# A change to a kernel

A Trainium2 kernel in raw Bass for eight cores. Each change is traced through the code before it is run; then its result is given, and at the end why.

## The inputs

From the reference program:

~~~python
D_MODEL = 1024
BATCH = 1
SEQ = 2048
DEPTH = 1
D_MIX = D_MODEL
D_CONV = D_MIX // 2
CONV_KERNEL = 31
D_GLA_V = D_MIX - D_CONV
D_GLA_K = D_GLA_V // 2
GLA_HEADS = 4
HEAD_K = D_GLA_K // GLA_HEADS
HEAD_V = D_GLA_V // GLA_HEADS
GATE_RANK = 16
GATE_TAU = 16.0
CHUNK = 64
D_FF = ((8 * D_MODEL + 3 * 256 - 1) // (3 * 256)) * 256
D_IN = 2 * D_CONV + 2 * D_GLA_K + 2 * D_GLA_V + GATE_RANK
EPS = 1e-6
kernel_name = "hybrid_conv_gla_adaln_block"
_drawn_inputs = setup_inputs
def setup_inputs(seed: int = 0) -> dict:
    key = jax.random.key(seed)
    ks = jax.random.split(key, 20)
    f32 = jnp.float32
    def nrm(k, shape, scale):
        return jax.random.normal(k, shape, f32) * scale
    return {
        "x": nrm(ks[0], (BATCH, SEQ, D_MODEL), 1.0),
        "c": nrm(ks[1], (BATCH, D_MODEL), 1.0),
        "w_ada": nrm(ks[2], (DEPTH, D_MODEL, 6 * D_MODEL), D_MODEL ** -0.5),
        "b_ada": nrm(ks[3], (DEPTH, 6 * D_MODEL), 0.02),
        "g_mix": 1.0 + nrm(ks[4], (DEPTH, D_MODEL), 0.02),
        "w_in": nrm(ks[5], (DEPTH, D_MODEL, D_IN), D_MODEL ** -0.5),
        "conv_w": nrm(ks[6], (DEPTH, CONV_KERNEL, D_CONV), CONV_KERNEL ** -0.5),
        "conv_b": nrm(ks[7], (DEPTH, D_CONV), 0.02),
        "ln_g": 1.0 + nrm(ks[8], (DEPTH, D_CONV), 0.02),
        "ln_b": nrm(ks[9], (DEPTH, D_CONV), 0.02),
        "w_a2": nrm(ks[10], (DEPTH, GATE_RANK, D_GLA_K), GATE_RANK ** -0.5),
        "b_a2": nrm(ks[11], (DEPTH, D_GLA_K), 0.02),
        "gla_norm_g": 1.0 + nrm(ks[12], (DEPTH, HEAD_V), 0.02),
        "w_out": nrm(ks[13], (DEPTH, D_MIX, D_MODEL), D_MIX ** -0.5),
        "g_ffn": 1.0 + nrm(ks[14], (DEPTH, D_MODEL), 0.02),
        "w_ffn_in": nrm(ks[15], (DEPTH, D_MODEL, 2 * D_FF), D_MODEL ** -0.5),
        "w_ffn_out": nrm(ks[16], (DEPTH, D_FF, D_MODEL), D_FF ** -0.5),
        "w_ada_final": nrm(ks[17], (D_MODEL, 2 * D_MODEL), D_MODEL ** -0.5),
        "b_ada_final": nrm(ks[18], (2 * D_MODEL,), 0.02),
        "g_final": 1.0 + nrm(ks[19], (D_MODEL,), 0.02),
    }
def setup_inputs(seed=0):
    import zlib
    import numpy as np
    out = dict(_drawn_inputs(seed))
    spreads = {}
    factors = {'g_mix': 4.868,
     'conv_b': 48.919,
     'ln_g': 64.0,
     'ln_b': 64.0,
     'b_a2': 8.0,
     'gla_norm_g': 8.0,
     'g_ffn': 15.584,
     'g_final': 9.499,
     'b_ada_final': 3.147}
    for name, (base, spread) in spreads.items():
        noise = np.random.default_rng([zlib.crc32(name.encode()), seed]).standard_normal(out[name].shape)
        drawn = base * np.exp(spread * noise) if base else spread * noise
        out[name] = __import__('jax').numpy.asarray(drawn.astype(out[name].dtype))
    for name, factor in factors.items():
        out[name] = (out[name] * factor).astype(out[name].dtype)
    return out
~~~

## The kernel

This version passes the check below. Parts that the changes do not touch are left out, as marked.

~~~python
from contextlib import ExitStack
import numpy as np
import concourse.bass as bass
from concourse import mybir
ALU = mybir.AluOpType
ACT = mybir.ActivationFunctionType
F32 = mybir.dt.float32
F32R = mybir.dt.float32r
U8 = mybir.dt.uint8
CORES = 8
P = 128
# ... lines 12 to 18 stand in the diff
TAPS, DC = 31, 512
HALO = TAPS - 1
TH = HALO + OWN
KD = D // P
CT = DC // P
RANK, DK = 16, 256
KT = DK // P
HV, DV = 512, 128
HEADS = HV // DV
HEAD_K = DK // HEADS
DF = 2816
FT = DF // P
PT = (T - OWN) // P
KA = RANK + DK
A = KT * NCH
W = 1024
RAW = 5
SPLIT = 6
# ... lines 37 to 39 left out
L = range(len(LEVELS))
# ... lines 41 to 44 left out
FIRST = (["a", "k0", "k1", "q0", "q1"] + [f"{s}{j}" for j in range(CT) for s in ("cg", "cv")]
         + [f"v{i}" for i in range(4)])
EARLIER = [n for i in range(PT + 1) for n in [f"xt{i}"] * (i < PT) + [f"xn{i - 1}"] * (i > 0)]
GATES = [f"og{j}" for j in range(CT)]
# ... lines 49 to 55 left out
USED += GATES[LAG:] + WOUT
for _f in range(FT + 1):
    USED += ([f"ga{_f}", f"up{_f}"] if _f < FT else []) + ([f"dn{_f - 1}"] if _f else [])
# ... lines 59 to 68 stand in the diff
         + [(PLACE[f"xn{i}"] + RAW, s) for i in sorted(BESIDE_TILE) for s in BESIDE_TILE[i]]
         + [(PLACE["ga0"], s) for s in BESIDE_OUT]
         + [(PLACE[f"dn{f}"] + 3 + RAW, s) for f in sorted(BESIDE_FFN) for s in BESIDE_FFN[f]])
SUMS = [s for _, s in FREED]
# ... lines 73 to 82 stand in the diff
        ("ln_g", CT), ("ln_b", CT), ("gla_g", 1)]
COL, NCOL = {}, 0
for _name, _n in VECS:
    COL[_name] = NCOL
    NCOL += _n
class Line:
    def __init__(self, sem, names):
        self.sem, self.names, self.next = sem, list(names), 0
        self.at = {n: i + 1 for i, n in enumerate(self.names)}
    def done(self, instruction, name):
        assert self.names[self.next] == name, (self.names[self.next], name)
        self.next = (self.next + 1) % len(self.names)
        instruction.then_inc(self.sem, 1)
    def wait(self, engine, name, unit=0):
        value = unit * len(self.names) + self.at[name]
        if value > 0:
            engine.wait_ge(self.sem, value)
def build_program():
# ... lines 101 to 131 left out
    with ExitStack() as ctx:
        def sem(name):
            return ctx.enter_context(nc.semaphore(name))
# ... lines 135 to 137 left out
        class Region:
# ... lines 139 to 143 left out
            def restart(self, at=0):
                self.next = self.base + at
                return self
            def put(self, name, shape, dtype=F32):
                size = int(np.prod(shape)) * (1 if dtype == U8 else 4)
                t = nc.alloc_sbuf_tensor_at(name, [P, *shape], dtype, offset=base + self.next)
                self.next += (size + 31) // 32 * 32
                assert self.next <= self.limit, (name, self.next, self.limit)
                return t
# ... lines 153 to 163 left out
        e_ssq = r.put("e_ssq", [PT])
# ... lines 165 to 168 left out
        raw = Region(RAW * W * 4).put("raw", [RAW, W])
        hi = Region(SPLIT * W * 4).put("hi", [SPLIT, W], F32R)
        lo = Region(SPLIT * W * 4).put("lo", [SPLIT, W], F32R)
# ... lines 172 to 175 left out
        mt = r_wkh.restart().put("mt", [KD, DK])
# ... lines 177 to 186 left out
        cb = r_xo.put("cb", [KA])
# ... lines 188 to 200 left out
        sq = r_wka.restart().put("sq", [D])
# ... lines 202 to 209 left out
        pacc = r_ada.put("pacc", [D])
        r_lq = Region(28 * 1024)
        lev = r_lq.put("lev", [len(LEVELS), A * C])
# ... lines 213 to 218 left out
        for n in "ab":
            u4.append(r_lq.put(f"u4{n}", [PARTS, TH - 2]))
            cw.append(r_lq.put(f"cw{n}", [PARTS * GROUPS, STEP]))
        wv = r_lq.restart().put("wv_sb", [KD, HV])
# ... lines 223 to 229 stand in the diff
        r_g = Region(6 * A * C * 4)
        g_la = r_g.put("g_la", [A * C])
        g_cum = r_g.put("g_cum", [A * C])
        g_q = r_g.put("g_q", [A * C])
# ... lines 234 to 239 stand in the diff
        r_sv = Region(2 * 4096)
        st = r_sv.put("st", [NCH, HEADS, C])
        vn = r_sv.put("vn", [NCH, HV])
# ... lines 243 to 250 left out
        later = r_kn.restart().put("later_sb", [P])
        upto = r_kn.put("upto_sb", [P])
        r_u = Region(CT * (TH + 1 + OWN) * 4)
# ... lines 254 to 260 stand in the diff
        la_lo = r_m.restart().put("la_lo", [2, DK], F32R)
        sog = r_m.restart().put("sog", [CT, OWN])
        r_s = Region(2 * OWN * 4)
# ... lines 264 to 268 left out
        bank = [ctx.enter_context(nc.psum_tensor(f"bank{b}", [P, NM], F32)) for b in range(8)]
        m_bank = [bank[4 + k // 2][:, k % 2 * DK:(k % 2 + 1) * DK] for k in range(KD)]
        out_bank = [[bank[4 + 2 * n + h] for h in range(2)] for n in range(NCH)]
        def vec(name, j=0):
            return vecs[:, COL[name] + j:COL[name] + j + 1]
# ... lines 274 to 279 left out
        def chunk(n):
            return slice(n * C, (n + 1) * C)
# ... lines 282 to 284 left out
        loaded = [sem(f"loaded{s}") for s in range(RAW)]
# ... lines 286 to 289 left out
        rows_out = [sem(f"rows_out{j}") for j in range(CT)]
# ... lines 291 to 295 left out
        mask_a = Line(sem("mask_a"), [f"{l}" for l in range(len(LEVELS) + 1)])
# ... lines 297 to 300 left out
        gain_v = Line(sem("gain_v"), ["sc1", "gain1"] + [f"sh1-{b}" for b in range(KD // 2)] + ["sh_bc", "cb", "sh2", "sc2", "gain2"])
        xn_a = Line(sem("xn_a"), [f"sq{q}" for q in range(4)] + ["ln", "rstd"])
# ... lines 303 to 305 left out
        h_a = Line(sem("h_a"), [f"hi{k}" for k in range(KD)])
        wk_a = Line(sem("wk_a"), [f"hi{k}" for k in range(KD)])
        wk_v = Line(sem("wk_v"), [f"lo{k}" for k in range(KD)])
        cb_p = Line(sem("cb_p"), ["cb"])
# ... lines 310 to 313 left out
        og_a = Line(sem("og_a"), GATES)
        conv_p = Line(sem("conv_p"), [f"c{j}" for j in range(CT)])
        conv_a = Line(sem("conv_a"), [f"c{j}" for j in range(CT)])
        gl_p = Line(sem("gl_p"), ["z", "kn"] + [f"lev{l}" for l in L] + ["diag0", "diag1"])
        gl_a = Line(sem("gl_a"), ["abs", "exp", "ln", "qb0", "qb1", "ecum"] + [f"kdec{a}" for a in range(A)]
                    + ["lexp0", "lexp1", "kn"])
        gl_v = Line(sem("gl_v"), ["min", "la"] + [f"cum{a}" for a in range(A)]
# ... lines 321 to 324 left out
        ep_t, ep_z, ep_r = (sem(f"ep_{n}") for n in ("turned", "gate", "sums"))
        e_sq = Line(sem("e_sq"), ["sq", "ln", "rstd"])
        e_g = Line(sem("e_g"), ["abs", "exp", "ln"])
# ... lines 328 to 333 left out
        ada_v = Line(sem("ada_v"), [f"{m}{k}" for m, k in SUMS])
        sum_p = Line(sem("sum_p"), ["sh2", "sc2"] + [f"{m}-{h}" for m in LATE[2:] for h in range(2)])
        row_v = Line(sem("row_v"), [f"gt1-{h}" for h in range(2)]
# ... lines 337 to 339 left out
        ln_v = Line(sem("ln_v"), ["c01", "c23", "sum"] + [f"d{j}" for j in range(CT)] + ["q01", "q23", "squares"]
                    + [f"{s}{j}" for s in ("n", "lo") for j in range(CT)])
        ln_a = Line(sem("ln_a"), [f"q{j}" for j in range(CT)] + ["ln", "rstd"]
# ... lines 343 to 351 stand in the diff
        x1_v = Line(sem("x1_v"), [f"{s}{q}" for q in QUARTERS for s in ("m", "x")])
        x1_a = Line(sem("x1_a"), [f"{s}{n}" for n in range(NCH) for s in ("sq0", "part", "sq1", "ln", "rstd", "diag")])
# ... lines 354 to 357 left out
        h2_a = Line(sem("h2_a"), [f"hi{k}" for k in range(KD)])
        ff_a = Line(sem("ff_a"), ["silu", "hi"])
# ... lines 360 to 366 left out
        x2_a = Line(sem("x2_a"), [f"{s}{n}" for n in range(NCH) for s in ("sq0", "part", "sq1", "ln", "rstd")])
# ... lines 368 to 372 left out
        def accumulated(engine, line, quarter, last):
            if quarter == QUARTERS[-1]:
                through(engine, last)
            else:
                line.wait(engine, quarter)
# ... lines 378 to 381 left out
        def _(sp):
            def stream(name):
# ... lines 384 to 386 left out
                sp.dma_start(raw[:, n % RAW], source(name)).then_inc(loaded[n % RAW], 16)
            def matrices(s):
                m, k = SUMS[s]
                if s >= 2:
                    before = SUMS[s - 2]
                    ada_v.wait(sp, f"{before[0]}{before[1]}")
                sp.dma_start(ada[:, s % 2], d_ada[2 + LATE.index(m), k]).then_inc(ada_in[s % 2], 16)
# ... lines 394 to 446 left out
            for name, n, columns in (("0", 0, slice(0, D)), ("10", 1, half(0)), ("11", 1, half(1))):
                out_v.wait(sp, name)
                sp.dma_start(d_out[chunk(n), columns], e_out[:, n, columns]).then_inc(out_done, 16)
            sp.wait_ge(out_done, 16 * 3)
        @block.gpsimd
        def _(pool):
# ... lines 453 to 458 left out
            for k in range(1, KD, 2):
                h2_a.wait(pool, f"hi{k}")
# ... lines 461 to 466 left out
        def _(act):
            def first_part(name):
                n = PLACE[name]
                act.wait_ge(loaded[n % RAW], 16 * (n // RAW + 1))
                if n >= SPLIT:
                    through(act, STREAM[n - SPLIT])
                act.activation(hi[:, n % SPLIT], raw[:, n % RAW], ACT.Copy).then_inc(split_hi, 1)
            def earlier_rstd(i, part):
# ... lines 475 to 486 stand in the diff
                    e_sq.wait(act, "ln", i)
                    e_sq.done(act.activation(e_rstd[:, i:i + 1], e_rstd[:, i:i + 1], ACT.Exp, scale=-0.5), "rstd")
            def own_first_part(k):
                gain_v.wait(act, f"sh1-{k // 2}")
# ... lines 491 to 502 left out
            xn_a.wait(act, "ln")
# ... lines 504 to 516 left out
            def fold(k0, k1):
                for k in range(k0, k1):
                    gain_v.wait(act, "gain1")
                    act.wait_ge(wka_in, 16)
                    wk_a.done(act.activation(wk_hi[:, k], wka[:, k], ACT.Copy, scale=mods["gain1"][:, k:k + 1]), f"hi{k}")
            def own_gate():
                gl_p.wait(act, "z")
# ... lines 524 to 542 left out
            def own_levels(part):
                ls = slice(0, 4) if part == 0 else slice(4, len(LEVELS))
                gl_v.wait(act, f"subk{3 if part == 0 else L[-1]}")
                gl_a.done(act.activation(lev[:, ls], lev[:, ls], ACT.Exp), f"lexp{part}")
# ... lines 547 to 571 left out
            def mask(l):
                act.wait_ge(masks_in, 16)
                of, w = (mask_in[:, l * (C // 2):(l + 1) * (C // 2)], C // 2) if l < len(LEVELS) else (eye[:], C)
                to = masks[:, l * NM:(l + 1) * NM].rearrange("p (a w) -> p a w", w=w)
                mask_a.done(act.activation(to, of.rearrange("p (a w) -> p a w", a=1).to_broadcast([P, NM // w, w]), ACT.Copy), f"{l}")
            beside = {2: lambda: fold(0, 4), 3: lambda: (own_gate(), fold(4, KD)), 5: lambda: (own_queries(), own_decays()),
# ... lines 578 to 600 left out
            def conv_norm(step):
                if step == 0:
                    for j in range(CT):
                        ln_v.wait(act, f"d{j}")
                        ln_a.done(act.activation(csq[j], conv[:, j], ACT.Square), f"q{j}")
                elif step == 1:
                    ln_p.wait(act, "v")
                    ln_a.done(act.activation(crs[:], bank[3][:, OWN:2 * OWN], ACT.Ln, scale=1.0 / DC, bias=eps[:]), "ln")
                    ln_a.wait(act, "ln")
                    ln_a.done(act.activation(crs[:], crs[:], ACT.Exp, scale=-0.5), "rstd")
                else:
                    for j in range(CT):
                        ln_v.wait(act, f"n{j}")
                        ln_a.done(act.activation(conv[:, j], conv[:, j], ACT.Silu, scale=vec("ln_g", j), bias=vec("ln_b", j)),
                                  f"y{j}")
                    for j in range(CT):
                        ln_a.wait(act, f"y{j}")
                        gl_p.wait(act, f"lev{L[-1]}")
                        ln_a.done(act.activation(yc_hi[:, j], conv[:, j], ACT.Copy), f"hi{j}")
            for part in range(2):
                earlier_rstd(0, part)
            for i in range(PT + LAG):
                j = i - 1
                if i == 2:
                    gl_p.wait(act, f"lev{L[-1]}")
                    act.dma_start(gt1[:], d_rows[0]).then_inc(row_in[0], 16)
# ... lines 627 to 649 left out
                if 1 <= i <= PT:
                    act.wait_ge(ep_r, i)
                    if j >= 2:
                        act.wait_ge(ev_lo, j - 1)
                        act.wait_ge(ev_s, j - 1)
# ... lines 655 to 661 stand in the diff
                if 1 <= i <= PT:
                    act.wait_ge(ev_k, j + 1)
# ... lines 664 to 672 stand in the diff
                              f"sq{h}{n}")
                    if h == 0:
# ... lines 675 to 680 stand in the diff
                line.wait(act, f"ln{n}")
                line.done(act.activation(n_rstd[:, m:m + 1], n_rstd[:, m:m + 1], ACT.Exp, scale=-0.5), f"rstd{n}")
            def own_gate_out(j):
                through(act, f"og{j}")
                og_a.done(act.activation(sog[:, j], bank[j % 2][:, 0:OWN], ACT.Silu), f"og{j}")
            gl_v.wait(act, "pickd1")
# ... lines 687 to 689 left out
            s_p.wait(act, "ksum")
# ... lines 691 to 698 left out
            s_p.wait(act, "kv")
# ... lines 700 to 705 left out
            for n in range(NCH):
                s_p.wait(act, f"o{n}")
                s_a.done(act.activation(rs[:, n], bank[0 if n == 0 else 3][:], ACT.Square), f"sq{n}")
                first_part(f"wo{n + 4}")
            for n in range(NCH):
                s_p.wait(act, f"ss{n}")
                s_a.done(act.activation(rs[:, n], bank[1 if n == 0 else 2][:], ACT.Ln, scale=1.0 / (DV * HEAD_K), bias=eps[:]), f"ln{n}")
# ... lines 713 to 733 stand in the diff
                        first_part(f"{s}{f + 1}")
                through(act, f"up{f}")
                if f >= 2:
# ... lines 737 to 740 left out
                if f in ROW_STEPS[::2]:
                    m = LATE[3 + ROW_STEPS.index(f) // 2]
                    ada_v.wait(act, f"{m}{KD - 1}")
# ... lines 744 to 747 left out
                    else:
                        sum_p.wait(act, f"{LATE[LATE.index(m) - 1]}-1")
# ... lines 750 to 757 left out
        def _(dve):
            def second_part(name):
                n = PLACE[name]
                dve.wait_ge(split_hi, n + 1)
                dve.tensor_tensor(lo[:, n % SPLIT], raw[:, n % RAW], hi[:, n % SPLIT].bitcast(F32),
                                  ALU.subtract).then_inc(split_lo, 1)
# ... lines 764 to 767 left out
            def mod_step(m, k, columns, name, before):
                n = m * KD + k
                dve.wait_ge(ada0_in[n % SLOTS0], 16 * (n // SLOTS0 + 1))
                to, of = acc0[:, m, columns], ada0[:, n % SLOTS0, columns]
# ... lines 772 to 816 left out
            def second_shift():
                sum_p.wait(dve, "sh2")
                gain_v.done(dve.tensor_tensor(mods["m_sh2"][:], bank[7][:, 0:KD], vecs[:, COL["sh2"]:COL["sh2"] + KD], ALU.add), "sh2")
# ... lines 820 to 827 left out
                gain_v.done(dve.tensor_copy(cb[:], bank[7][:, 0:KA]), "cb")
# ... lines 829 to 852 left out
            def own_levels(l0, l1):
                zero_p.wait(dve, "ql")
                for l in range(l0, l1):
                    s = LEVELS[l]
                    gl_a.wait(dve, "lexp0" if l < 4 else "lexp1")
                    e3 = pairs(lev[:, l], s)
                    for e in range(2):
                        r = slice(e * HEAD_K, (e + 1) * HEAD_K)
                        gl_v.done(dve.tensor_tensor(ql[r, l, :, e].rearrange("p a (r w) -> p a r w", w=s),
                                                    lev[r, l].rearrange("p (a r w) -> p a r w", a=A, w=2 * s)[:, :, :, s:2 * s],
                                                    g_q[r, :].rearrange("p (a r w) -> p a r w", a=A, w=2 * s)[:, :, :, s:2 * s],
                                                    ALU.mult), f"q{'ab'[e]}{l}")
                    gl_v.done(dve.tensor_tensor(e3[:, :, 0:s], e3[:, :, 0:s], pairs(g_k[:], s)[:, :, 0:s], ALU.mult), f"k{l}")
            st_all = st[:].rearrange("p n h t -> p (n h t)")
            def own_picks(l0, l1):
                if l0 == 0:
                    zero_p.wait(dve, "st")
                for l in range(l0, l1):
                    s = LEVELS[l]
                    gl_p.wait(dve, f"lev{l}")
                    mask_a.wait(dve, f"{l}")
                    if l:
                        gl_v.wait(dve, f"pick{l - 1}")
# ... lines 876 to 878 left out
            def own_diagonal():
                gl_v.wait(dve, f"pick{L[-1]}")
                mask_a.wait(dve, f"{len(LEVELS)}")
                for n in range(NCH):
                    gl_p.wait(dve, f"diag{n}")
# ... lines 884 to 893 left out
            def vector_step(m, k):
                s = SUMS.index((m, k))
                dve.wait_ge(ada_in[s % 2], 16 * (s // 2 + 1))
                if k == 0:
                    if LATE.index(m):
                        last = LATE[LATE.index(m) - 1]
                        if last in LATE[:2]:
                            sum_p.wait(dve, last)
                        elif last == "gt1":
                            sum_p.wait(dve, "gt1-1")
                        else:
                            row_v.wait(dve, f"{last}-lo")
                    ins = dve.tensor_scalar(pacc[:], ada[:, s % 2], cact[:, 0:1], None, ALU.mult)
                else:
                    ada_v.wait(dve, f"{m}{k - 1}")
                    ins = dve.scalar_tensor_tensor(pacc[:], ada[:, s % 2], cact[:, k:k + 1], pacc[:], ALU.mult, ALU.add)
                ada_v.done(ins, f"{m}{k}")
# ... lines 911 to 927 stand in the diff
                if step == -1:
                    conv_a.wait(dve, f"c{CT - 1}")
                    for to, of, name in ((csq[0], (conv[:, 0], conv[:, 1]), "c01"), (csq[1], (conv[:, 2], conv[:, 3]), "c23"),
                                         (crs[:], (csq[0], csq[1]), "sum")):
                        if name == "sum":
                            ln_v.wait(dve, "c23")
                        ln_v.done(dve.tensor_tensor(to, *of, ALU.add), name)
                elif step == 0:
                    ln_p.wait(dve, "mean")
                    for j in range(CT):
                        ln_v.done(dve.scalar_tensor_tensor(conv[:, j], bank[3][:, 0:OWN], -1.0 / DC, conv[:, j],
                                                           ALU.mult, ALU.add), f"d{j}")
                elif step == 1:
                    for to, of, name in ((csq[0], csq[1], "q01"), (csq[2], csq[3], "q23"), (csq[0], csq[2], "squares")):
                        ln_a.wait(dve, f"q{CT - 1}")
                        if name == "squares":
                            ln_v.wait(dve, "q23")
                        ln_v.done(dve.tensor_tensor(to, to, of, ALU.add), name)
                elif step == 2:
                    ln_a.wait(dve, "rstd")
                    for j in range(CT):
                        ln_v.wait(dve, f"d{j}")
                        ln_v.done(dve.tensor_tensor(conv[:, j], conv[:, j], crs[:], ALU.mult), f"n{j}")
                else:
                    for j in range(CT):
                        ln_a.wait(dve, f"hi{j}")
                        ln_v.done(dve.tensor_tensor(yc_lo[:, j], conv[:, j], yc_hi[:, j].bitcast(F32), ALU.subtract), f"lo{j}")
            def row_sum(to, name, h, b):
                dve.wait_ge(row_in[{"gt1": 0, "gt2": 1, "scf": 2, "shf": 3}[name]], 16)
                sum_p.wait(dve, f"{name}-{h}")
                row_v.done(dve.tensor_tensor(to[:, half(h)], b[:], to[:, half(h)], ALU.add), f"{name}-{h}")
            def second_gain():
                sum_p.wait(dve, "sc2")
                gain_v.done(dve.tensor_tensor(mods["m_sc2"][:], bank[3][:, 0:KD], vecs[:, COL["sc2"]:COL["sc2"] + KD], ALU.add), "sc2")
                gain_v.wait(dve, "sc2")
# ... lines 963 to 978 left out
            def earlier_keys(i):
                e_sq.wait(dve, "rstd", i)
# ... lines 981 to 984 left out
                if i == 0:
                    gain_v.wait(dve, "cb")
                dve.scalar_tensor_tensor(e_ka[:, i % 2], bank[i % 2][:, 0:KA], e_rstd[:, i:i + 1], cb[:],
                                         ALU.mult, ALU.add).then_inc(ev_ka, 1)
            def earlier_decayed(j):
                dve.wait_ge(e_e, j + 1)
                dve.wait_ge(ev_ka, j + 1)
                dve.scalar_tensor_tensor(e_dec[:, j % 2], e_ka[:, j % 2, RANK:KA], valid[:, j:j + 1], e_dec[:, j % 2],
                                         ALU.mult, ALU.mult).then_inc(ev_k, 1)
            def earlier_rest(j):
# ... lines 995 to 998 left out
                dve.scalar_tensor_tensor(e_lo[:, j % 2], e_dec[:, j % 2], e_rstd[:, j:j + 1], e_hi[:, j % 2].bitcast(F32),
                                         ALU.mult, ALU.subtract).then_inc(ev_lo, 1)
# ... lines 1001 to 1005 left out
            def carried_queries():
                gl_p.wait(dve, "diag1")
# ... lines 1008 to 1011 left out
            second_part("xt1")
            own_picks(0, 3)
            earlier_gate(0)
# ... lines 1015 to 1020 stand in the diff
            second_part("xt2")
            own_picks(5, len(LEVELS))
            own_diagonal()
            earlier_rest(0)
            for i in range(2, PT + LAG):
# ... lines 1026 to 1033 left out
                elif i <= PT:
                    earlier_gate_rest(j)
                    if i < PT:
# ... lines 1037 to 1044 stand in the diff
                    vector_step(m, k)
                if i == PT - 1:
                    second_part(f"xn{i}")
# ... lines 1048 to 1064 left out
            for k in range(KD):
                s_a.wait(dve, f"t{k}")
                s_v.done(dve.scalar_tensor_tensor(mt[:, k], m_bank[k], mods["gain1"][:, k:k + 1], mt[:, k], ALU.mult, ALU.add), f"mt{k}")
            second_part("wo0")
# ... lines 1069 to 1074 stand in the diff
                ins = dve.scalar_tensor_tensor(state1[:, f], state0[:, f], g_ecum[:, (f * NCH + 1) * C - 1:(f * NCH + 1) * C],
                                               bank[2][:, (KT + f) * DV:(KT + f + 1) * DV], ALU.mult, ALU.add)
            s_v.done(ins, "s1")
# ... lines 1078 to 1102 stand in the diff
                else:
                    line.wait(dve, f"m{n}{h}")
                    line.done(dve.tensor_tensor(x1[:, n, half(h)], x1[:, n, half(h)], gated[:, 2 * n + h], ALU.add), f"x{n}{h}")
            dve.wait_ge(xown_in, 16)
            row_v.wait(dve, "gt1-1")
            s_p.wait(dve, "s")
            for n, h in QUARTER:
# ... lines 1110 to 1115 stand in the diff
                x1_p.wait(dve, f"t{NCH - 1}{k // 2}")
                if k >= 4:
                    h2_a.wait(dve, f"hi{k - 4}")
                    if k % 2:
                        h2_p.wait(dve, f"lo{k - 4}")
                    else:
                        h2_v.wait(dve, f"lo{k - 4}")
# ... lines 1123 to 1136 stand in the diff
                if f - 1 - ROW_AFTER in ROW_STEPS:
                    i, h = divmod(ROW_STEPS.index(f - 1 - ROW_AFTER), 2)
                    row_sum(rows[:, i], LATE[3 + i], h, bank[3])
# ... lines 1140 to 1143 left out
                if f >= 2:
                    ff_a.wait(dve, "hi", f - 2)
# ... lines 1146 to 1149 left out
                ff_a.wait(dve, "hi", f)
                ff_v.done(dve.tensor_tensor(act_lo[:, f % 2], af[:, f % 2], act_hi[:, f % 2].bitcast(F32), ALU.subtract), "lo")
                for m, k in BESIDE_FFN.get(f, []):
                    vector_step(m, k)
                if f in ROW_STEPS[::2]:
                    m = LATE[3 + ROW_STEPS.index(f) // 2]
                    row_a.wait(dve, m)
                    if m != "gt2":
                        sum_p.wait(dve, f"{LATE[LATE.index(m) - 1]}-1")
# ... lines 1159 to 1164 left out
            def finish(n, columns, name):
                x2_a.wait(dve, f"rstd{n}")
                out_v.done(dve.scalar_tensor_tensor(e_out[:, n, columns], e_out[:, n, columns], n_rstd[:, NCH + n:NCH + n + 1],
                                                    rows[:, 2, columns], ALU.mult, ALU.add), name)
            x1_v.wait(dve, f"x{QUARTERS[-1]}")
# ... lines 1170 to 1184 left out
        def _(pe):
# ... lines 1186 to 1207 left out
            def column_sum(out, acc, line, name, count=KD):
                columns = iter(range(KD))
                def some():
                    for _ in range(count):
                        j = next(columns)
                        ins = pe.matmul(out[:, j:j + 1], acc[:, j * P:(j + 1) * P], ones[:, 0:1], start=True, stop=True)
                    if j == KD - 1:
                        line.done(ins, name)
                return some
# ... lines 1217 to 1245 left out
            def shift_products():
                gain_v.wait(pe, "sh_bc")
                pe.wait_ge(wka_in, 16)
                xn_a.wait(pe, "ln")
# ... lines 1250 to 1252 left out
            def own_kn():
                gl_v.wait(pe, "kd")
                gain_v.wait(pe, f"sh1-{KD // 2 - 1}")
# ... lines 1256 to 1258 left out
            def own_level(l):
                gl_v.wait(pe, f"k{l}")
                b = bank[4 + (l + 2) % 4]
                if l == 0:
                    gain_v.wait(pe, "gain1")
                if l == 1:
                    gain_v.wait(pe, "sh2")
                if l == 2:
                    gl_v.wait(pe, "min")
# ... lines 1268 to 1270 left out
                if l >= 4:
                    gl_v.wait(pe, f"pick{l - 4}")
# ... lines 1273 to 1278 left out
            def own_diagonal():
                gl_a.wait(pe, "qb1")
                for n in range(NCH):
                    gl_v.wait(pe, f"pick{3 + n}")
                    for f in range(KT):
# ... lines 1284 to 1293 stand in the diff
                if j == 0:
                    proj_a.wait(pe, f"cg{CT - 1}")
                elif j == 2:
                    gain_v.wait(pe, "sc2")
# ... lines 1298 to 1303 left out
                                        skip_group_check=True)
                conv_p.done(ins, f"c{j}")
            beside = {2: own_gate, 3: shift_products, 12: own_kn}
# ... lines 1307 to 1313 stand in the diff
                            before = PROJ[p - 4]
# ... lines 1315 to 1321 stand in the diff
                if n in beside:
                    beside[n]()
            def earlier_project(i):
# ... lines 1325 to 1329 left out
                    ev_g.wait(pe, "min", i - 2)
                else:
                    for name in PROJ[-4:]:
# ... lines 1333 to 1339 stand in the diff
                c = [slice(k * P, (k + 1) * P) for k in range(KD)]
                ins = three(b[:, 0:KA], [(hi[:, s, c[k]], lo[:, s, c[k]], wk_hi[:, k], wk_lo[:, k]) for k in range(KD)], beside=sums)
                free(ins, f"xt{i}")
# ... lines 1343 to 1364 left out
            def earlier_update(i, part):
# ... lines 1366 to 1368 left out
                if i == 0:
                    gl_v.wait(pe, "pickd1")
# ... lines 1371 to 1376 left out
            def row_sum(name, h, b):
                if h and name != "gt1":
                    row_v.wait(pe, f"{name}-0")
                if name == "gt1":
                    ada_v.wait(pe, f"{name}{KD - 1}")
# ... lines 1382 to 1391 left out
            def conv_norm(step):
                if step == 0:
                    ln_v.wait(pe, "sum")
                    ln_p.done(pe.matmul(bank[3][:, 0:OWN], ones[:], crs[:], start=True, stop=True), "mean")
                else:
                    ln_v.wait(pe, "squares")
                    ln_p.done(pe.matmul(bank[3][:, OWN:2 * OWN], ones[:], csq[0], start=True, stop=True), "v")
            def gate(j):
# ... lines 1400 to 1402 left out
                else:
                    og_a.wait(pe, f"og{j - 2}")
# ... lines 1405 to 1422 left out
            for i in range(2, PT + LAG):
# ... lines 1424 to 1436 left out
                if i <= PT:
                    earlier_decays(i - 1)
# ... lines 1439 to 1446 stand in the diff
            pe.wait_ge(wv_in, 16 * len(WV_AFTER))
            def head(h):
# ... lines 1449 to 1460 left out
            def project_out(k, n, h):
# ... lines 1462 to 1464 left out
                else:
                    s_v.wait(pe, f"lo{n}")
# ... lines 1467 to 1469 left out
            def attend(n):
                b = bank[0 if n == 0 else 3]
                if n == 0:
                    s_a.wait(pe, "s")
                    qd_v.wait(pe, "qd")
                    og_a.wait(pe, "og2")
                else:
                    s_v.wait(pe, "s1")
                    ln_a.wait(pe, "ln")
# ... lines 1479 to 1609 left out
    before = np.concatenate([np.zeros((T - OWN, D), x.dtype), x], axis=0)
    maps = []
    for core in range(CORES):
        own = x[core * OWN:(core + 1) * OWN]
        earlier = before[core * OWN:core * OWN + PT * P].reshape(PT, P, D)[::-1]
# ... lines 1615 to 1624 left out
~~~

## The check

Each version is built for the chip and then run in the instruction-level simulator with its race detector on. The run must end, and the outputs must be finite and agree with the reference within bounds. A version can fail by a data race, a semaphore race, a deadlock, NaN or inf, wrong values, a read of memory that it has not written, or a refusal by the build. The simulator fills memory that was never written with NaN and refuses most reads of bytes that still belong to an earlier tile.

## Change 1, to the kernel above

~~~diff
--- before.py
+++ after.py
@@ -12,7 +12,7 @@
 EPS = 1e-6
 GATE_TAU = 16.0
 C = 128
-LEVELS = [64, 32, 16, 8, 4, 2, 1]
+LEVELS = [1, 64, 32, 16, 8, 4, 2]
 T, D = 2048, 1024
 OWN = T // CORES
 NCH = OWN // C
@@ -59,10 +59,10 @@
 PLACE = {name: n for n, name in enumerate(STREAM)}
 RELEASED = {name: n + 1 for n, name in enumerate(USED)}
 LATE = ["sh2", "sc2", "gt1", "gt2", "scf", "shf"]
-BESIDE_OWN = {n: [("sh2", k)] for k, n in enumerate((0, 1, 4, 6, 7, 9, 11, 13))} | {16: [("sc2", 0), ("sc2", 1)]}
+BESIDE_OWN = {n: [("sh2", k)] for k, n in enumerate((0, 1, 4, 6, 7, 9, 11, 13))} | {16: [("sc2", 0)]}
 GT1_LATE = 2
-BESIDE_TILE = {2: [("sc2", 2)], 3: [("sc2", 3), ("sc2", 4)], 4: [("sc2", 5), ("sc2", 6)], 5: [("sc2", 7)],
-               6: [("gt1", 0)], 7: [("gt1", 1), ("gt1", 2)], 8: [("gt1", 3), ("gt1", 4)], 12: [("gt1", 5)]}
+BESIDE_TILE = {1: [("sc2", 1)], 2: [("sc2", 2)], 3: [("sc2", 3)], 4: [("sc2", 4), ("sc2", 5)], 5: [("sc2", 6), ("sc2", 7)],
+               8: [("gt1", 0), ("gt1", 1)], 9: [("gt1", 2), ("gt1", 3)], 12: [("gt1", 4)], 13: [("gt1", 5)]}
 BESIDE_OUT = [("gt1", k) for k in range(KD - GT1_LATE, KD)]
 BESIDE_FFN = {m * 6 + j: [(LATE[3 + m], 2 * j), (LATE[3 + m], 2 * j + 1)] for m in range(3) for j in range(KD // 2)}
 FREED = ([(n + AHEAD + RAW, s) for n in sorted(BESIDE_OWN) for s in BESIDE_OWN[n]]
@@ -73,10 +73,10 @@
 GROUPS, PARTS = 8, 4
 SHIFTS = 4
 STEP = P // SHIFTS
-CONV_TILE = {3: 0, 4: 1, 7: 2, 8: 3}
-SUM_TILE = 6
+CONV_TILE = {4: 0, 5: 1, 8: 2, 9: 3}
+SUM_TILE = 7
 ROWS_OUT = {"v2": 0, "xt0": 1, "xn0": 2, "xt3": 3}
-ROWS_BACK = {"xn3": 0, "xt5": 1, "xn6": 2, "xn7": 3}
+ROWS_BACK = {"xn3": 0, "xn4": 1, "xn7": 2, "xn8": 3}
 WV_AFTER = ["xn11", "xn12", "xn13", "og1"]
 WV_PART = KD // len(WV_AFTER)
 VECS = [("c", KD), ("sh1", KD), ("sc1", KD), ("sh2", KD), ("sc2", KD), ("g_mix", KD), ("g_ffn", KD), ("conv_b", CT),
@@ -223,7 +223,6 @@
         yc_hi = r_lq.put("yc_hi", [CT, OWN], F32R)
         yc_lo = r_lq.put("yc_lo", [CT, OWN], F32R)
         gt1 = r_lq.put("gt1", [D])
-        e_sqo = r_lq.restart(KD * HV * 4 + D * 4).put("e_sqo", [D])
         rows = r_lq.restart().put("rows_sb", [4, D])
         r_qd = Region(4096)
         qd = r_qd.put("qd", [A, 2, C])
@@ -234,6 +233,7 @@
         g_k = r_g.put("g_k", [A * C])
         g_kd = r_g.put("g_kd", [A * C])
         g_ecum = r_g.put("g_ecum", [A * C])
+        e_squares = r_g.restart().put("e_squares", [D])
         rs = r_g.restart().put("rs", [NCH, HEADS * C])
         oy = r_g.put("oy", [NCH, HEADS * C])
         state0 = r_g.put("state0", [KT, DV])
@@ -254,7 +254,6 @@
         u = r_u.put("u", [CT, TH + 1])
         conv = r_u.put("conv", [CT, OWN])
         csq = r_u.restart().put("csq", [CT, OWN])
-        e_sq0 = r_u.restart().put("e_sq0", [D])
         x1 = r_u.restart().put("x1", [NCH, D])
         r_m = Region((len(LEVELS) + 1) * NM)
         masks = r_m.put("masks_sb", [(len(LEVELS) + 1) * NM], U8)
@@ -343,9 +342,9 @@
                     + [f"{s}{j}" for s in ("y", "hi") for j in range(CT)])
         s_p = Line(sem("s_p"), ["ksum", "s", "kv", "o0", "o1", "ss0", "ss1"])
         s_a = Line(sem("s_a"), [f"t{k}" for k in range(KD)]
-                   + ["s", "sq0", "sq1", "ln0", "rstd0", "ln1", "rstd1", "hi0", "hi1"])
-        s_v = Line(sem("s_v"), [f"mt{k}" for k in range(KD)] + ["s1"]
-                   + [f"{s}{n}" for n in range(NCH) for s in ("g", "sog", "y", "lo")])
+                   + ["s", "sq0", "sq1"] + [f"{s}{n}" for n in range(NCH) for s in ("ln", "rstd", "hi")])
+        s_v = Line(sem("s_v"), [f"mt{k}" for k in range(KD)] + ["sog", "s1", "g0", "g1"]
+                   + [f"{s}{n}" for n in range(NCH) for s in ("y", "lo")])
         QUARTER = [(n, h) for n in range(NCH) for h in range(2)]
         QUARTERS = [f"{n}{h}" for n, h in QUARTER]
         wo_p = Line(sem("wo_p"), QUARTERS[:-1])
@@ -475,12 +474,8 @@
                 n = PLACE[f"xn{i}"]
                 if part == 0:
                     act.wait_ge(loaded[n % RAW], 16 * (n // RAW + 1))
-                    if i == 0:
-                        for j in range(CT):
-                            act.wait_ge(rows_out[j], 16)
-                    elif i == 4:
-                        gl_p.wait(act, f"lev{L[-1]}")
-                    e_sq.done(act.activation(e_sq0[:] if i < 4 else e_sqo[:], raw[:, n % RAW], ACT.Square, accum_out=e_ssq[:, i:i + 1]), "sq")
+                    gl_v.wait(act, f"subk{L[-1]}")
+                    e_sq.done(act.activation(e_squares[:], raw[:, n % RAW], ACT.Square, accum_out=e_ssq[:, i:i + 1]), "sq")
                 else:
                     e_sq.wait(act, "sq", i)
                     e_sq.done(act.activation(e_rstd[:, i:i + 1], e_ssq[:, i:i + 1], ACT.Ln, scale=1.0 / D, bias=eps[:]), "ln")
@@ -655,7 +650,7 @@
                     act.activation(e_dec[:, j % 2], bank[2][:, 0:DK], ACT.Exp).then_inc(e_e, 1)
                 if i in CONV_TILE:
                     conv_out(CONV_TILE[i])
-                if i == 12:
+                if i == 13:
                     conv_norm(1)
                 if i < PT - 1:
                     first_part(f"xn{i}")
@@ -664,9 +659,9 @@
                     if j >= 2:
                         through(act, f"xn{j - 2}")
                     act.activation(e_hi[:, j % 2], e_dec[:, j % 2], ACT.Copy, scale=e_rstd[:, j:j + 1]).then_inc(e_h, 1)
-                if i == 10:
+                if i == 11:
                     conv_norm(0)
-            def row_rstd(line, of, n, m):
+            def row_rstd(line, of, n, m, between=()):
                 for h in range(2):
                     of.wait(act, f"x{n}{h}")
                     line.done(act.activation(sq[:, half(h)], x1[:, n, half(h)], ACT.Square, accum_out=n_ssq[:, 2 * m + h:2 * m + h + 1]),
@@ -675,6 +670,8 @@
                         line.wait(act, f"sq0{n}")
                         line.done(act.activation(n_rstd[:, m:m + 1], n_ssq[:, 2 * m:2 * m + 1], ACT.Identity, scale=1.0 / D, bias=eps[:]),
                                   f"part{n}")
+                        for name in between:
+                            first_part(name)
                 line.wait(act, f"sq1{n}")
                 line.done(act.activation(n_rstd[:, m:m + 1], n_ssq[:, 2 * m + 1:2 * m + 2], ACT.Ln, scale=1.0 / D,
                                          bias=n_rstd[:, m:m + 1]), f"ln{n}")
@@ -713,21 +710,19 @@
                 s_a.wait(act, f"ln{n}")
                 s_a.done(act.activation(rs[:, n], rs[:, n], ACT.Exp, scale=-0.5), f"rstd{n}")
                 first_part(f"wo{n + 6}")
-            for n in range(NCH):
                 s_v.wait(act, f"y{n}")
                 s_a.done(act.activation(yg_hi[:, :, chunk(n)], oy[:, n].rearrange("p (h t) -> p h t", h=HEADS), ACT.Copy), f"hi{n}")
             first_part("ga0")
             first_part("up0")
             for n in range(NCH):
-                row_rstd(x1_a, x1_v, n, n)
+                row_rstd(x1_a, x1_v, n, n, [] if n == 0 else ["dn0", "ga1"])
                 x1_a.wait(act, f"rstd{n}")
                 x1_a.done(act.activation(diag[:, n], eye[:], ACT.Copy, scale=n_rstd[:, n:n + 1]), f"diag{n}")
-            first_part("dn0")
             for k in range(KD):
                 h2_v.wait(act, f"t{k}")
                 h2_a.done(act.activation(h2_hi[:, k], h2t[:, k % 4], ACT.Copy), f"hi{k}")
-                if k in (1, 4):
-                    first_part("ga1" if k == 1 else "up1")
+                if k == 3:
+                    first_part("up1")
             for f in range(FT):
                 for s in ("ga", "up"):
                     if 0 < f < FT - 1:
@@ -911,17 +906,19 @@
             beside = {0: shift_columns, 2: lambda: fold(0, 4), 3: lambda: (own_gate(), fold(4, KD), shift_products()),
                       4: lambda: own_subtract(0, 2), 5: lambda: own_subtract(2, 4), 7: lambda: own_subtract(4, 6),
                       8: lambda: (own_subtract(6, 7), own_kd()), 9: lambda: own_levels(0, 2),
-                      10: lambda: own_levels(2, 4), 12: lambda: own_levels(4, 6), 13: lambda: own_levels(6, 7), 16: second_shift}
+                      10: lambda: own_levels(2, 4), 12: lambda: own_levels(4, 5), 14: lambda: own_levels(5, 6), 15: lambda: own_levels(6, 7)}
             for n, name in enumerate(FIRST):
                 if STREAM[n + AHEAD] in FIRST + ["xt0"]:
                     second_part(STREAM[n + AHEAD])
                 if name in BY_V:
                     conv_input(name)
+                if n == len(FIRST) - 1:
+                    second_shift()
                 for m, k in BESIDE_OWN.get(n, []):
                     vector_step(m, k)
                 if n in beside:
                     beside[n]()
-                if n == 13:
+                if n == 15:
                     set_v.done(dve.memset(e_at[0:RANK + 1, :], 1.0), "eaT")
                     set_v.done(dve.memset(e_ksum[:], 0.0), "ksum")
             def conv_norm(step):
@@ -1015,6 +1012,8 @@
             own_picks(3, 4)
             earlier_gate_rest(0)
             second_part("xn0")
+            for m, k in BESIDE_TILE[1]:
+                vector_step(m, k)
             earlier_keys(1)
             own_picks(4, 5)
             earlier_decayed(0)
@@ -1037,8 +1036,8 @@
                         earlier_keys(i)
                 if i == SUM_TILE:
                     second_gain()
-                if i in (9, 10, 11, 13):
-                    conv_norm((9, 10, 11, 13).index(i) - 1)
+                if i in (10, 11, 12, 14):
+                    conv_norm((10, 11, 12, 14).index(i) - 1)
                 if i + 1 < PT:
                     second_part(f"xt{i + 1}")
                 for m, k in BESIDE_TILE.get(i, [])[:1]:
@@ -1069,6 +1068,8 @@
             conv_norm(3)
             second_part("wo1")
             second_part("wo2")
+            og_a.wait(dve, f"og{CT - 1}")
+            s_v.done(dve.tensor_scalar(sog[:], sog[:], vec("gla_g"), HEAD_K ** -0.5, ALU.mult, ALU.mult), "sog")
             s_p.wait(dve, "kv")
             s_a.wait(dve, "s")
             for f in range(KT):
@@ -1078,25 +1079,23 @@
             second_part("wo3")
             for m, k in BESIDE_OUT:
                 vector_step(m, k)
-            second_part("wo4")
-            second_part("wo5")
+            s_v.wait(dve, "sog")
             for n in range(NCH):
+                s_p.wait(dve, f"o{n}")
+                s_v.done(dve.tensor_tensor(oy[:, n].rearrange("p (h t) -> p h t", h=HEADS),
+                                           bank[0 if n == 0 else 3][:].rearrange("p (h t) -> p h t", h=HEADS), sog[:, :, chunk(n)],
+                                           ALU.mult), f"g{n}")
+                second_part(f"wo{4 + n}")
+            for n in range(NCH):
+                s_a.wait(dve, f"rstd{n}")
+                s_v.wait(dve, f"g{n}")
+                s_v.done(dve.tensor_tensor(oy[:, n], oy[:, n], rs[:, n], ALU.mult), f"y{n}")
                 second_part(f"wo{6 + n}")
-                s_a.wait(dve, f"rstd{n}")
-                s_v.done(dve.tensor_scalar(rs[:, n], rs[:, n], vec("gla_g"), HEAD_K ** -0.5, ALU.mult, ALU.mult), f"g{n}")
-                og_a.wait(dve, f"og{CT - 1}")
-                s_v.wait(dve, f"g{n}")
-                s_v.done(dve.tensor_tensor(rs[:, n].rearrange("p (h t) -> p h t", h=HEADS),
-                                           rs[:, n].rearrange("p (h t) -> p h t", h=HEADS), sog[:, :, chunk(n)], ALU.mult), f"sog{n}")
-                s_v.wait(dve, f"sog{n}")
-                s_v.done(dve.tensor_tensor(oy[:, n], bank[0 if n == 0 else 3][:], rs[:, n], ALU.mult), f"y{n}")
                 s_a.wait(dve, f"hi{n}")
                 s_v.done(dve.tensor_tensor(yg_lo[:, :, chunk(n)], oy[:, n].rearrange("p (h t) -> p h t", h=HEADS),
                                            yg_hi[:, :, chunk(n)].bitcast(F32), ALU.subtract), f"lo{n}")
             for h in range(2):
                 row_sum(gt1, "gt1", h, bank[1 + h])
-            second_part("ga0")
-            second_part("up0")
             def residual(line, gains, n, h, step):
                 if step == 0:
                     line.done(dve.tensor_tensor(gated[:, 2 * n + h], out_bank[n][h][:], gains[:, half(h)], ALU.mult), f"m{n}{h}")
@@ -1110,6 +1109,8 @@
                 accumulated(dve, wo_p, f"{n}{h}", WOUT[-1])
                 for step in range(2):
                     residual(x1_v, gt1, n, h, step)
+                if n == 0:
+                    second_part(["ga0", "up0"][h])
             gain_v.wait(dve, "gain2")
             gain_v.wait(dve, "sh2")
             def ffn_input(k):
@@ -1123,14 +1124,15 @@
                 h2_v.done(dve.tensor_scalar(h2t[:, k % 4], bank[1 + k // 2][:, k % 2 * OWN:(k % 2 + 1) * OWN],
                                             mods["gain2"][:, k:k + 1], mods["m_sh2"][:, k:k + 1], ALU.mult, ALU.add), f"t{k}")
             second_part("dn0")
+            second_part("ga1")
             ffn_input(0)
             ffn_input(1)
             for k in range(KD):
                 if k % 2 == 0:
                     h2_a.wait(dve, f"hi{k}")
                     h2_v.done(dve.tensor_tensor(h2_lo[:, k], h2t[:, k % 4], h2_hi[:, k].bitcast(F32), ALU.subtract), f"lo{k}")
-                if k in (2, 5):
-                    second_part("ga1" if k == 2 else "up1")
+                if k == 4:
+                    second_part("up1")
                 if k + 2 < KD:
                     ffn_input(k + 2)
             for f in range(FT):
@@ -1284,10 +1286,6 @@
                         ins = pe.matmul(bank[5 + n][:, f * 2 * C:(f + 1) * 2 * C], fn(g_k[:], f, n),
                                         qd[:, f * NCH + n].rearrange("p e t -> p (e t)"), start=True, stop=True)
                     gl_p.done(ins, f"diag{n}")
-            def second_shift():
-                ada_v.wait(pe, f"sh2{KD - 1}")
-                gain_v.wait(pe, "cb")
-                return column_sum(bank[7], pacc, sum_p, "sh2", 2)
             def convolve(j):
                 b, buf = bank[3], j % 2
                 pe.wait_ge(rows_back[buf], 16 * (SHIFTS + 1) * (j // 2 + 1))
@@ -1307,7 +1305,6 @@
             for n, name in enumerate(FIRST):
                 if name[0] == "v":
                     s, i = made(name), int(name[1])
-                    sums = second_shift() if i == 3 else None
                     for m in range(NCH):
                         p = len(PROJ) - NCH + m
                         if i == 0:
@@ -1315,7 +1312,7 @@
                             (proj_v if before in BY_V else proj_a).wait(pe, before)
                         t = slice(HALO + m * C, HALO + (m + 1) * C)
                         ins = three(bank[p % 4][:], [(h_hi[:, 2 * i + k, t], h_lo[:, 2 * i + k, t], hi[:, s, half(k)], lo[:, s, half(k)])
-                                                     for k in range(2)], start=i == 0, stop=i == 3, beside=sums)
+                                                     for k in range(2)], start=i == 0, stop=i == 3)
                     free(ins, name)
                 else:
                     free(project(name), name)
@@ -1333,7 +1330,11 @@
                         if PROJ.index(name) % 4 == i % 4:
                             (proj_v if name in BY_V else proj_a).wait(pe, name)
                 sums = None
-                if i == SUM_TILE:
+                if i == 0:
+                    ada_v.wait(pe, f"sh2{KD - 1}")
+                    gain_v.wait(pe, "cb")
+                    sums = column_sum(bank[7], pacc, sum_p, "sh2", 1)
+                elif i == SUM_TILE:
                     ada_v.wait(pe, f"sc2{KD - 1}")
                     conv_a.wait(pe, "c1")
                     sums = column_sum(bank[3], pacc, sum_p, "sc2", 1)
@@ -1439,8 +1440,8 @@
                 free(earlier_update(i - LAG, 1), f"xn{i - LAG}")
                 if i < PT:
                     earlier_gate(i)
-                if i in (9, 11):
-                    conv_norm((9, 11).index(i))
+                if i in (10, 12):
+                    conv_norm((10, 12).index(i))
             gate(2)
             gate(3)
             s_v.wait(pe, f"mt{KD - 1}")
~~~

### Trace

1. Hunks in order.
 - `LEVELS` becomes `[1, 64, 32, 16, 8, 4, 2]`, still seven.
 - `BESIDE_OWN`, `BESIDE_TILE`, `CONV_TILE`, `SUM_TILE` and `ROWS_BACK` are rescheduled.
 - `e_sqo` and `e_sq0` go; `e_squares` `[D]` sits at the start of `r_g`.
 - `s_a` and `s_v` name orders change.
 - `earlier_rstd` drops the `rows_out` and `lev` waits and gains `subk6`.
 - ACT: `conv_norm` moves a tile later; `row_rstd` gets `between`; `hi{n}` joins the rstd loop; `dn0`, `ga1`, `up1` splits move.
 - DVE: `own_levels`, `second_shift`, the memsets and `conv_norm` move; `BESIDE_TILE[1]` is added; `sog` is scaled in place; `g{n}` writes `oy` from banks 0 and 3; `ga0`, `up0`, `ga1`, `up1` second parts move.
 - PE: the sh2 column sum moves from `v3` to `earlier_project(0)`; `conv_norm` moves to 10 and 12.

2. Levels. Masks, `lev`, `ql`, picks and banks are indexed by l, with s read from `LEVELS[l]`. At l=0, s=1, the `(r w)` view has width 2 and slice `1:2`, which is legal. The `lexp` split stays 4+3. DVE now does levels 0-1, 2-3, 4, 5, 6 at n=9, 10, 12, 14, 15: all seven, in `gl_v` order. Mask construction on the host is not printed.

3. `e_squares`: A=4, C=128, so `g_la` and `g_cum` are 2048 bytes each and the new buffer is exactly those 4096 bytes. Could a reader of `g_cum` remain? DVE subtractions are closed by `gl_v.wait(act, f"subk{L[-1]}")`. ACT's `ecum` and `kdec` precede `lexp0` in `gl_a`. `rs` takes the same bytes later, first written by ACT `sq0`, after all the earlier squares, each of which ACT waits for by `e_sq.wait(act, "sq", i)`. The bodies reading `g_la` are left out.

4. Removed waits. The four `rows_out` waits protected `u` from `e_sq0`, which no longer exists. `csq` also overlays `u`; its first write waits `conv_a c3`, which follows the conv products fed by the returned rows. The `lev6` wait protected `r_lq` from `e_sqo`, also gone.

5. sh2 sum. PE at i=0 waits `sh27` and `cb`, then `column_sum(..., 1)` is called beside eight k products: 8 columns, so j reaches 7 and `sum_p sh2` fires. DVE runs `second_shift` at n=16 (FIRST has 17 names). Could this deadlock with xt0 unsplit? `second_part(STREAM[n + AHEAD])` for position 17 is issued at or before n=16, ahead of the shift; `conv_input("v3")`, if that is DVE's, is ahead too. Bank 7 is next used by level 1, which waits `gain_v sh2`. `vector_step("sc2", 0)` follows the shift on DVE and waits `sum_p sh2` before rewriting `pacc`.

6. Matrix schedule. sc2: 0 at OWN 16, then 1, 2, 3, (4,5), (6,7) at tiles 1-5; gt1: (0,1), (2,3), 4, 5 at 8, 9, 12, 13, then 6, 7. All are covered in order. Tile 1: `PLACE["xn1"] + RAW` = 21+5 = 26 if the stream is FIRST then EARLIER. Were matrix sc2-1 itself loaded at position 26, stream 25 would first need xt2 split, and DVE splits xt2 after this step: a cycle. The name `FREED`, two `ada` slots and `ada_v.wait` on s-2 suggest instead that a position marks step s freeing its slot for s+2; then sc2-1 was loaded at sh2-7's place. The SP loop is left out, so this stays a risk, not a finding.

7. Conv. Products at 4, 5, 8, 9; sc2 sum at 7. PE waits `conv_a c1` before the sum, and `convolve(2)` waits `gain_v sc2`: bank 3 is ordered. Norm: DVE 10, PE 10, DVE 11, ACT 11, DVE 12, PE 12, ACT 13, DVE 14. Each producer precedes its consumer, and the whole chain moved by one.

8. Lines. DVE issues mt, `sog`, `s1`, `g0 g1`, `y0 lo0 y1 lo1`: equal to the new `s_v`. ACT issues `sq0 sq1`, then ln, rstd, hi per n: equal to `s_a`. Run n=0: ACT splits wo6, then waits y0; DVE needs rstd0 for y0, then wo6 (already split), then hi0. No cycle. wo4 and wo5 follow `sq0`, `sq1`; DVE asks for them after g0, g1.

9. `sog` is scaled after `og3`; `s_v.wait(dve, "sog")` closes the read. `g{n}` has one PSUM input, bank 0 or 3, which is legal. `oy` covers old `g_q`, `g_k`; PE read them for diag before `o{n}`. The product o·silu·g·scale·rstd is the same up to rounding. `y` in place waits `g{n}` and `rstd{n}`; `lo` waits `hi`.

10. Same-bank question: ACT `sq{n}` reads bank 0 (or 3) after `o{n}`, and DVE `g{n}` reads the same bank after `o{n}`. Does anything order them? Formerly `y{n}` waited `rstd{n}`, after `sq{n}`. Now nothing does; for n=0 both can start together. The Trainium skill's PSUM page says ScalarE-read against VectorE-read on one bank and quadrant collides on hardware. No bytes change, so it is no ordinary data race; whether the simulator's bank check counts two reads is not shown. This stays open.

11. Tail. ga0 and up0 split on DVE after quarters 00 and 01; ACT splits them before `row_rstd`. dn0 and ga1 are split by ACT after `x10`, which DVE issues before its `second_part("dn0")`. up1 is split after hi3, consumed after lo4. The split order ga0, up0, dn0, ga1, up1 is kept on both engines.

12. Weighing. Writes, counters and formulas close as far as the lines are printed. Two points remain: the unordered read pair on banks 0 and 3, and the unseen SP placement at tile 1. The riskiest new access is DVE's `g{n}` read; against PE's write it is closed by `s_p.wait(dve, f"o{n}")`. Since the remaining pair only reads, a pass is somewhat likelier, with a bank conflict the main alternative.

Verdict before the run: it passes the check (chance of passing: 60 in 100).

### Result

The version failed with a data race.

~~~text
PsumBankConflict: PSUM bank conflict (core 0): DVE READ(bank0) and the earlier Activation READ(bank0) both use PSUM bank 0, partitions 0-31, and nothing orders them: the earlier instruction is Activation instruction #288 and engine DVE is only synchronized with Activation instructions through #282.
Prior Instruction I-1339 : ACT Activation out=[dt.float32@rs_120_set:[[1024, 128], [1, 512]]] in=[dt.float32@bank0_set:[[512, 128], [1, 512]], 0, 1, 0] func=ActivationFunctionType.Square  update:S[s_a]++1
Current Instruction I-2570 : DVE TensorTensor out=[dt.float32@oy_121_set:[[1024, 128], [1, 512]]] in=[dt.float32@bank0_set:[[512, 128], [1, 512]], dt.float32@sog_140_set:[[1024, 128], [256, 4], [1, 128]]] op=AluOpType.mult  update:S[s_v]++1
~~~

## Trying a fix

Step 10 found this pair: Activation #288, the `Square` reading bank 0 into `rs`, and the DVE `mult` into `oy`. DVE is synchronized only through #282. The repair is to order `g{n}` behind `sq{n}`, in both passes, because bank 3 has the same slip.

~~~diff
--- before.py
+++ after.py
@@ -1083,4 +1083,5 @@
             for n in range(NCH):
                 s_p.wait(dve, f"o{n}")
+                s_a.wait(dve, f"sq{n}")
                 s_v.done(dve.tensor_tensor(oy[:, n].rearrange("p (h t) -> p h t", h=HEADS),
                                            bank[0 if n == 0 else 3][:].rearrange("p (h t) -> p h t", h=HEADS), sog[:, :, chunk(n)],
~~~

`s_a` reaches 10 at `sq0` and 11 at `sq1`, so each wait closes its bank's read pair. ACT issues both squares without needing `g{n}`; `wo4` between them precedes any split DVE still owes, and `o1` needs only the earlier `s1`, so no cycle shows. The early `oy` write and the moved splits of the tail keep a small risk, since some of their partners are left out. Chance of passing: 86 in 100.

The patched version passed the check.

The run confirms that the added wait closes the read pair in both passes; the patched version was not run on a chip. It cures the fault and gives up the overlap of each square with `g{n}`. "`o1` needs only the earlier `s1`" is false: `attend(1)` also has `ln_a.wait(pe, "ln")`, and some of its lines are left out. The forecast's remark on `wo4` likewise rests partly on left-out lines.

## Why change 1 failed

The Trainium skill's PSUM page decides the case: two engines on one bank and quadrant collide, reads against reads included. Before the change DVE read the bank in `y{n}`, behind `s_a.wait(dve, f"rstd{n}")`, and `rstd{n}` follows both squares. On a chip, overlapping reads would raise `PSUM_COLLISION`, end with status 1004 and could give wrong values; this kernel was not run on one.

The trace in hindsight. Step 10 found the right pair and the lost protection, then left it open with "whether the simulator's bank check counts two reads is not shown". Step 12 turned that into a pass because "the remaining pair only reads". The check's list does not name PSUM bank conflicts, so how the detector treats two reads was not printed; but the PSUM page that step 10 cited says read against read collides, so "No bytes change" was no ground for expecting a pass. Both waits on `o{n}` were printed, and they do not order the two readers.

Step 9 passed the operand with "one PSUM input, bank 0 or 3, which is legal"; that holds but says nothing of ACT's access to the bank. Step 12 also named PE's write as the thing to guard against in `g{n}`, where ACT's read was. Step 9's "PE read them for diag before `o{n}`" does not cover `g_q`: the printed diag product reads `g_k` and `qd`. This had no part in the failure.

The tile 1 loading doubt in steps 6 and 12 did not materialise: the patched version passes.

To carry over. When a change adds or moves an engine's access to a PSUM bank, look for something that orders it against every other engine's access to the same quadrant of that bank, reads included; a shared wait on the matmul that filled the bank does not order two readers.
